# A change to a kernel

A Trainium2 kernel in raw Bass. Each change is traced through the code before it is run; then its result is given, and at the end why.

## The inputs

From the reference program:

~~~python
D_MODEL = 2048
BATCH = 1
SEQ = 256
DEPTH = 1
CONV_CH = 1024
CONV_K = 31
N_HEADS = 8
QK_NOPE = 128
QK_ROPE = 64
V_HEAD = 128
QK_HEAD = QK_NOPE + QK_ROPE
Q_LORA = 768
KV_LORA = 512
ATTN_CH = N_HEADS * V_HEAD
MIX_WIDTH = CONV_CH + ATTN_CH
IN_COLS = 2 * CONV_CH + Q_LORA + KV_LORA + QK_ROPE
ROPE_THETA = 10000.0
Q_BLOCK = 128
D_FF = ((8 * D_MODEL // 3 + 255) // 256) * 256
EPS = 1e-6
MIX_WIDTH_2 = D_MODEL
HEAD_DIM = 128
ATTN_WIDTH = MIX_WIDTH_2 // 2
ATTN_HEADS = ATTN_WIDTH // HEAD_DIM
KV_HEADS = 2
GQA_GROUP = ATTN_HEADS // KV_HEADS
WINDOW = 128
ATTN_BLOCK = 128
GLA_WIDTH = MIX_WIDTH_2 - ATTN_WIDTH
GLA_HEADS = 4
GLA_KEY_WIDTH = GLA_WIDTH // 2
GLA_DK = GLA_KEY_WIDTH // GLA_HEADS
GLA_DV = GLA_WIDTH // GLA_HEADS
GLA_DECAY_RANK = 16
GLA_GATE_NORMALIZER = 16.0
GLA_CHUNK = 64
D_FF_2 = 5632
CONV_WIDTH = 3
NORM_EPS = 1e-6
IN_TOTAL = sum(IN_WIDTHS)
_drawn_inputs = setup_inputs
def setup_inputs(seed=0):
    out = dict(first_inputs(seed))
    for name, value in second_inputs(seed + 1).items():
        if name != "x":
            out[name + "_2"] = value
    return out
def setup_inputs(seed=0):
    import zlib
    import numpy as np
    out = dict(_drawn_inputs(seed))
    spreads = {}
    factors = {'conv_ln_b': 3.958,
     'norm1_g_2': 5.277,
     'attn_q_norm_g_2': 8.0,
     'attn_k_norm_g_2': 8.0,
     'attn_sink_2': 8.0,
     'gla_ba_fwd_2': 7.547,
     'gla_ba_bwd_2': 7.451,
     'gla_out_norm_g_2': 8.0,
     'norm2_g_2': 5.915,
     'conv_b_2': 6.333}
    for name, (base, spread) in spreads.items():
        noise = np.random.default_rng([zlib.crc32(name.encode()), seed]).standard_normal(out[name].shape)
        drawn = base * np.exp(spread * noise) if base else spread * noise
        out[name] = __import__('jax').numpy.asarray(drawn.astype(out[name].dtype))
    for name, factor in factors.items():
        out[name] = (out[name] * factor).astype(out[name].dtype)
    return out
~~~

## The kernel

This version passes the check below. Parts that the changes do not touch are left out, as marked.

~~~python
from contextlib import ExitStack
import numpy as np
import concourse.bass as bass
from concourse import mybir
F32 = mybir.dt.float32
F32R = mybir.dt.float32r
I32 = mybir.dt.int32
ALU = mybir.AluOpType
ACT = mybir.ActivationFunctionType
X = mybir.AxisListType.X
P = 128
SEQ = 256
TOK = SEQ // P
DM = 2048
KD = DM // P
NB = 512
EPS = 1e-6
RING = 4
MASKED = -3.0e38
CONV = 1024
CC = CONV // P
TAPS = 31
HEADS = 8
# ... lines 24 to 26 left out
QC, KVC = QL // P, KVL // P
Z1 = QL + KVL + ROPE
DFF = 5632
FC = DFF // P
FB = DFF // NB
THETA = 10000.0
HD = 128
KVH = 2
GH, DK, DV, RANK, CHUNK = 4, 128, 256, 16, 64
# ... lines 36 to 38 left out
QA, KA, VA, QG, KG, VG, GG, LR = 0, 1024, 1280, 1536, 2048, 2560, 3584, 4608
B2_ORDER = [9, 3, 4, 5, 6, 7, 2, 1, 8, 0]
GLA0, GLA_STEP = 51, 5
# ... lines 42 to 49 stand in the diff
    SHAPES.extend([(kc, width(b)) for b in range(blocks) for kc in tiles])
    return start
IN1_COLS = [(0, 512), (1024, 512), (512, 512), (1536, 512), (2048, 448), (2496, 448), (2944, 448)]
T_IN1 = _phase(7, [2] * 8, lambda b: IN1_COLS[b][1])
# ... lines 54 to 56 left out
T_FF1 = _phase(2 * FB, [2] * 8, lambda b: NB)
DN_TILES = [2] * 20 + [1] * 4
T_DN1 = _phase(4, DN_TILES, lambda b: NB)
T_IN2 = _phase(10, [2] * 8, lambda b: W2)
T_OUT2 = _phase(8, [2] * 4, lambda b: NB)
T_FF2 = _phase(2 * FB, [2] * 8, lambda b: NB)
# ... lines 63 to 67 left out
F_XT1, F_LAT, F_MIX1, F_XT2, F_FF1 = 0, 8, 13, 17, 25
F_XT3 = F_FF1 + 2 * FB
F_MIX2, F_XT4 = F_XT3 + 8, F_XT3 + 16
GAINS = [("pre_mix_norm", KD), ("q_norm", QC), ("kv_norm", KVC), ("conv_b", CC), ("conv_ln_g", CC),
         ("conv_ln_b", CC), ("conv_out_norm", CC), ("attn_out_norm", CC), ("pre_ffn_norm", KD),
         ("norm1_g_2", KD), ("norm2_g_2", KD)]
G_AT, _n = {}, 0
for _name, _k in GAINS:
# ... lines 76 to 81 stand in the diff
        def sb(name, shape, dt=F32):
            return ctx.enter_context(nc.sbuf_tensor(name, shape, dt))
        def overlay(tensors, stay=False):
# ... lines 85 to 93 left out
        x_sb = sb("x_sb", [P, TOK, DM])
# ... lines 95 to 97 left out
        ident = sb("ident", [P, P])
        ones = sb("ones", [P, P])
        gains = sb("gains", [P, G_ROWS])
# ... lines 101 to 109 left out
        invf = sb("invf", [P, 96])
        ss = sb("ss", [P, 64])
        ms = sb("ms", [P, 64])
        rstd = sb("rstd", [P, 64])
# ... lines 114 to 116 left out
        sinkb = sb("sinkb", [P, HEADS])
        decay = sb("decay", [P, 2, GH * NCH])
        y_dn, _, grow_dn = overlay([("y_dn", [P, TOK * DM], F32), ("under_grow", [P, DM], F32), ("grow_dn", [P, DM], F32)])
        hT_hi = sb("hT_hi", [P, KD, SEQ], F32R)
        hT_lo = sb("hT_lo", [P, KD, SEQ], F32R)
        z1, uT, cv, q1, kv1, attn1, qkT, qpeT, att1_s, att1_p, kpe, kpeT = overlay([
# ... lines 123 to 136 left out
        _, y_out = overlay([("under_y", [P, taken], F32), ("y_out", [P, TOK * DM], F32)])
        z2, gb, qT2, kT2, fac, kaT, gqk, gla_g, at_sb = overlay([
# ... lines 139 to 150 left out
        rows, = overlay([("rows", [P, 8, P], F32)])
# ... lines 152 to 155 left out
        ps = ctx.enter_context(nc.psum_tensor("ps", [P, 8, NB], F32))
# ... lines 157 to 163 left out
        hi_ready, lo_ready, tile_used = sem("hi_ready"), sem("lo_ready"), sem("tile_used")
        gemm_free = [sem("gemm_free0"), sem("gemm_free1")]
        tp_ready, tp_hi, tp_free = sem("tp_ready"), sem("tp_hi"), sem("tp_free")
        x_landed, params_landed, late_landed, grow_landed, out_landed = (
            sem("x_landed"), sem("params_landed"), sem("late_landed"), sem("grow_landed"), sem("out_landed"))
        rows_landed = sem("rows_landed")
        ident_ready, consts_ready, masks_ready = sem("ident_ready"), sem("consts_ready"), sem("masks_ready")
        rows_T, gains_ready = sem("rows_T"), sem("gains_ready")
# ... lines 172 to 176 left out
        at_T, at_qk, at_S, at_max, at_exp, at_PT, at_pT, at_PV, at_out = (
# ... lines 178 to 182 left out
        row_sq, row_y, x_new = sem("row_sq"), sem("row_y"), sem("x_new")
# ... lines 184 to 191 left out
        qk_normed, at_sum, half_added = sem("qk_normed"), sem("at_sum"), sem("half_added")
        def chunks(w):
            return w[0].rearrange("(c p) n -> p c n", p=P)
        w_in, w_uq, w_ukv, w_out = chunks(a["w_in"]), chunks(a["w_uq"]), chunks(a["w_ukv"]), chunks(a["w_out"])
        w_gate, w_up, w_down = chunks(a["w_gate"]), chunks(a["w_up"]), chunks(a["w_down"])
        w_in2, w_out2, w_up2, w_down2 = (chunks(a["w_in_2"]), chunks(a["w_out_2"]), chunks(a["w_up_2"]),
# ... lines 198 to 200 left out
        def cols(n, w=NB):
            return bass.ts(n, w)
        def in_sbuf(eng, B, base=0):
            eng.wait_ge(gemm_free[B % 2], base + B // 2 + 1)
# ... lines 205 to 212 left out
        QK_PARTS = [("k", 8, 2, 6, 1), ("qa", 4, 4, 7, 0), ("qb", 0, 4, 9, 0)]
        gb_flat = gb[:].rearrange("p a d n -> p (a d n)")
        ps_flat = ps[:].rearrange("p b n -> p (b n)")
        ss4 = ss[:, 56:64]
        block = ctx.enter_context(nc.Block())
        @block.sync
# ... lines 219 to 224 stand in the diff
                if c0 >= RING:
                    sp.wait_ge(lo_ready, c0 - RING + 1 + step)
                sp.dma_start(raw[:, s, :kc, :width], w[:, k0:k0 + kc, at]).then_inc(raw_landed[s], 16)
            def load_block(c0, step, w, tiles, at):
                k0 = 0
                for n, kc in enumerate(tiles):
                    load(c0 + n, step, w, k0, at)
                    k0 += kc
            def rows_phase(c0, w, tiles):
                T = len(tiles)
# ... lines 235 to 242 stand in the diff
                load_block(T_UKV + 2 * b, 0, w_ukv, [2] * 2, cols(b))
            for half in range(2):
                for n in range(4):
                    for i in range(4):
                        load(T_OUT1 + 16 * half + 4 * n + i, 0, w_out, CC * (1 - half) + 2 * i, cols(n))
# ... lines 248 to 253 left out
            for b, n in enumerate(B2_ORDER):
                load_block(T_IN2 + 8 * b, 0, w_in2, [2] * 8, slice(n * W2, (n + 1) * W2))
            for g in range(16):
# ... lines 257 to 263 stand in the diff
            for n in range(4):
                sp.wait_ge(row_y, 9 + n)
                sp.dma_start(out[0, :, cols(n)].rearrange("(t p) n -> p t n", p=P), x_sb[:, :, cols(n)])\
                  .then_inc(out_landed, 16)
            sp.wait_ge(out_landed, 16 * 4)
# ... lines 269 to 277 left out
        def r_of(tensor, name, lo=0, n=None):
            at, k = R[name]
            return tensor[:, at + lo:at + lo + (k - lo if n is None else n)]
        @block.gpsimd
        def _(pool):
# ... lines 283 to 292 left out
            for at, sign in ((0, 1), (2 * P, 1), (3 * P, -1)):
                step(pool.affine_select(out=masks[:, at:at + P], in_=masks[:, at:at + P], compare_op=ALU.is_ge,
                                        fill=MASKED, base=0, pattern=[[-sign, P]], channel_multiplier=sign))
            for d, (m, c) in enumerate([(-1, 1), (1, -1)]):
                step(pool.affine_select(out=tri[:, d, :], in_=tri[:, d, :], compare_op=ALU.is_ge, fill=0.0,
                                        base=0, pattern=[[c, P]], channel_multiplier=m))
                step(pool.affine_select(out=tri[:, d, 0:CHUNK], in_=tri[:, d, 0:CHUNK], compare_op=ALU.is_ge,
                                        fill=0.0, base=CHUNK - 1, pattern=[[0, CHUNK]], channel_multiplier=-1))
                step(pool.affine_select(out=tri[:, d, CHUNK:P], in_=tri[:, d, CHUNK:P], compare_op=ALU.is_ge,
                                        fill=0.0, base=-CHUNK, pattern=[[0, CHUNK]], channel_multiplier=1))
            step(pool.tensor_copy(gmask[:], tri[:]))
            step(pool.affine_select(out=gmask[:, 1, :], in_=gmask[:, 1, :], compare_op=ALU.is_gt, fill=0.0,
                                    base=0, pattern=[[-1, P]], channel_multiplier=1))
            pool.iota(posf[:, 1, :], pattern=[[P, TOK]], base=0, channel_multiplier=1,
                      allow_small_or_imprecise_dtypes=True).then_inc(masks_ready, 1)
            def conv_pair(g):
                c, base = 4 * g + 2, (TAPS - 1) * g
# ... lines 310 to 324 left out
            def rotate(part):
# ... lines 326 to 328 left out
                x1, x2 = qk[:, :, :, 0:half], qk[:, :, :, half:HD]
# ... lines 330 to 352 left out
        def _(pe):
            def gemm_tile(c0, step, A, k0, banks, start, stop):
                kc, width = SHAPES[c0]
                s = c0 % RING
                pe.wait_ge(lo_ready, c0 + 1 + step)
                for k in range(kc):
                    for t in range(TOK):
                        o = banks(t, width)
                        first, last = start and k == 0, stop and k == kc - 1
                        xh, xl = A[0][:, k0 + k, t * P:(t + 1) * P], A[1][:, k0 + k, t * P:(t + 1) * P]
                        wh, wl = w_hi[:, s, k, :width], w_lo[:, s, k, :width]
                        pe.matmul(o, xh, wh, start=first, stop=False)
                        pe.matmul(o, xh, wl, start=False, stop=False)
                        mm = pe.matmul(o, xl, wh, start=False, stop=last)
                mm.then_inc(tile_used, 1)
            def pair(p):
                return lambda t, width: ps[:, 2 * p + t, :width]
            H = (hT_hi, hT_lo)
            def fill(F, src, n, wait=None):
                if F >= 4:
                    pe.wait_ge(tp_free, F - 3)
                for k in range(2):
                    for t in range(TOK):
                        mm = pe.transpose(ps[:, 4 + F % 4, k * SEQ + t * P:k * SEQ + (t + 1) * P],
                                          src[:, t, (2 * n + k) * P:(2 * n + k + 1) * P], ident[:])
                mm.then_inc(tp_ready, 1)
            def with_fills(c0, F, src, ready, banks):
                for n in range(4):
                    ready(n)
                    fill(F + n, src, n)
                for n in range(8):
                    pe.wait_ge(tp_free, F + n + 1)
                    gemm_tile(c0 + n, 0, H, 2 * n, banks, n == 0, n == 7)
                    if n < 4:
                        ready(n + 4)
# ... lines 388 to 415 stand in the diff
                    pe.wait_ge(tp_free, 8)
                for f in range(2):
# ... lines 418 to 443 left out
            def up_tiles(first, lo, hi):
                for g in range(lo, hi):
# ... lines 446 to 449 left out
                    pe.wait_ge(tp_free, F_LAT + n + 1)
# ... lines 451 to 529 left out
            for g in range(32):
                half, b, i = g // 16, g // 4, g % 4
                if g == 2:
                    pe.wait_ge(conv_tap, TAPS * CC // 2)
                    pe.wait_ge(pool_add, 2 * (TAPS - 1))
                    pe.wait_ge(tp_free, F_MIX1 + 4)
# ... lines 536 to 554 left out
                if g < 4:
                    pe.wait_ge(tp_free, F_MIX1 + i + 1)
# ... lines 557 to 559 left out
            def rows_tiles(c0, step, A, tiles, lo, hi, banks):
                k0 = sum(tiles[:lo])
                for n in range(lo, hi):
                    gemm_tile(c0 + n, step, A, k0, banks, n == 0, n == len(tiles) - 1)
                    k0 += tiles[n]
            def rows_rest(c0, A, tiles):
                T = len(tiles)
# ... lines 567 to 573 stand in the diff
            def ff1_turn(j):
                pe.wait_ge(gemm_free[1], G_FF1 + 1 + j)
                for f in range(2):
                    pe.wait_ge(tp_free, F_FF1 + f - 1 + 2 * j)
# ... lines 578 to 592 left out
            A = (aT_hi, aT_lo)
            pe.wait_ge(gemm_free[0], G_FF1 + FB)
            rows_tiles(T_DN1, 0, A, DN_TILES, 0, 4, pair(0))
            ff1_turn(FB - 1)
            rows_tiles(T_DN1, 0, A, DN_TILES, 4, 20, pair(0))
# ... lines 598 to 604 stand in the diff
                    if n == 0:
                        pe.wait_ge(gemm_free[b % 2], G_IN2 + b // 2)
                    gemm_tile(T_IN2 + g, 0, H, 2 * n, pair(b % 2), n == 0, n == 7)
            in2_tiles(8, 12)
            in_sbuf(pe, 0, G_IN2)
            pe.wait_ge(tp_free, F_XT3 + 8)
# ... lines 611 to 736 left out
            def attn2_S(i):
                g = HEAD_ORDER[i] * KVH // HEADS
                pe.wait_ge(at_qk, HEADS + i // 2 + 1)
                if i == 0:
                    pe.wait_ge(kpe_ready, 5)
                    pe.wait_ge(tp_free, F_MIX2 + 3)
# ... lines 743 to 748 left out
            def attn2_PT(i):
                pe.wait_ge(at_exp, HEADS + i + 1)
                if i == 0:
                    pe.wait_ge(tp_free, F_MIX2 + 4)
# ... lines 753 to 758 left out
            def attn2_PV(i):
                g = HEAD_ORDER[i] * KVH // HEADS
                pe.wait_ge(at_pT, HEADS + i + 1)
                if i >= 1:
                    pe.wait_ge(at_out, HEADS + i)
# ... lines 764 to 769 left out
            def attn2_fill(p):
                pe.wait_ge(at_out, HEADS + 2 * p + 2)
                pe.wait_ge(at_qk, HEADS + min(p + 2, 4))
                pe.wait_ge(tp_free, F_MIX2 + 4 + p)
                for k in range(2):
                    h = HEAD_ORDER[2 * p + k]
                    for t in range(TOK):
# ... lines 777 to 782 stand in the diff
                    gated_fill(80 - MIX_FILL + g)
                if g % 4 == 0 and g // 4 < 4:
# ... lines 785 to 794 left out
                if g < 16:
                    b, i = g // 4, g % 4
                    k0 = CC + 2 * i
                    if g < 4:
                        pe.wait_ge(tp_free, F_MIX2 + i + 1)
                    if i == 0 and b == 1:
                        pe.wait_ge(gemm_free[1], G_FF2)
                    if i == 0 and b >= 2:
                        pe.wait_ge(half_added, b - 1)
# ... lines 804 to 816 stand in the diff
                for c in range(4):
                    for t in range(TOK):
# ... lines 819 to 825 stand in the diff
            ff_tiles(T_FF2 + 8, 0, 1, 4, 8)
            with pe.Fori(1, FB) as j:
                pe.wait_ge(gemm_free[0], G_FF2 + j)
                ff_tiles(T_FF2, 16 * j, 0, 0, 4)
# ... lines 830 to 837 left out
            pe.wait_ge(gemm_free[0], G_FF2 + FB)
            rows_tiles(T_DN2, 0, A, DN_TILES, 0, 4, pair(0))
            pe.wait_ge(ct_free, 2 * FB - 1)
            ff2_turn(FB - 1, 1)
            rows_tiles(T_DN2, 0, A, DN_TILES, 4, 20, pair(0))
            pe.wait_ge(aT_ready, FB)
# ... lines 844 to 846 left out
        def _(act):
            done = [0]
            def split_hi(c0, step):
                kc, width = SHAPES[c0]
                s = c0 % RING
                act.wait_ge(raw_landed[s], landed(c0, step))
                if c0 >= RING:
                    act.wait_ge(tile_used, c0 - RING + 1 + step)
                act.activation(w_hi[:, s, :kc, :width], raw[:, s, :kc, :width], ACT.Copy).then_inc(hi_ready, 1)
            def hi_upto(n):
                for g in range(done[0], n):
                    split_hi(g, 0)
                done[0] = max(done[0], n)
# ... lines 860 to 867 left out
            def fill_hi(F, dst, k, gain=None, bank=None):
                act.wait_ge(tp_ready, F + 1)
                b = 4 + F % 4
                for i in range(2):
                    at = G_AT[gain[0]] + gain[1] + i if gain else None
                    ins = act.activation(dst[:, k + i, :], ps[:, b, i * SEQ:(i + 1) * SEQ], ACT.Copy,
                                         **({"scale": gains[:, at:at + 1]} if gain else {}))
# ... lines 875 to 903 stand in the diff
                hi_upto(n + 1)
            act.wait_ge(x_landed, 16 * TOK)
            for t in range(TOK):
                ins = squares(kv1[:, t, :], x_sb[:, t, :], "x0", t)
            ins.then_inc(sq_done, 1)
            hi_upto(11)
            def scaled(B, gend, dst, name, at, width, func=ACT.Copy, free=True):
                act.wait_ge(tile_used, gend)
# ... lines 912 to 918 left out
            def cu_evac(g):
                for f in range(2):
                    act.wait_ge(cu_ready, 2 * g + f + 1)
                    c = 4 * g + 2 * f
                    act.activation(uT[:, c:c + 2, TAPS - 1:], ps[:, 6 + f, :].rearrange("p (c s) -> p c s", c=2),
                                   ACT.Copy).then_inc(cu_free, 1)
# ... lines 925 to 939 left out
            def z1_block(b):
                act.wait_ge(tile_used, T_IN1 + 8 * (b + 5))
                for t in range(TOK):
                    ins = act.activation(z1[:, t, b * 448:(b + 1) * 448], ps[:, 2 * (b % 2) + t, :448], ACT.Copy,
                                         scale=r_of(rstd, "x0", t, 1))
# ... lines 945 to 1035 left out
            def y_squares(n):
# ... lines 1037 to 1041 left out
                ins.then_inc(row_sq, 1)
# ... lines 1043 to 1045 left out
            def row_squares(c_end, step, n, y):
                act.wait_ge(tile_used, c_end + step)
                for t in range(TOK):
# ... lines 1049 to 1056 stand in the diff
            def with_fills(c0, F, gain):
                hi_upto(c0 + 4)
                for n in range(4):
                    fill_hi(F + n, hT_hi, 2 * n, (gain, 2 * n))
                for n in range(4, 8):
# ... lines 1062 to 1068 stand in the diff
                for t in range(TOK):
                    ins = act.activation(gate_s[:, t, :], ps[:, t, :], ACT.Silu, scale=r_of(rstd, "x1", t, 1))
                ins.then_inc(gemm_free[0], 1)
            def turn_hi(j):
                for f in range(2):
                    act.wait_ge(tp_ready, F_FF1 + f + 1 + 2 * j)
                    act.activation(aT_hi_flat[:, bass.ts(2 * j + f, 2 * SEQ)], ps[:, 4 + f, :], ACT.Copy).then_inc(tp_hi, 1)
# ... lines 1076 to 1089 left out
            act.dma_start(grow_dn[:], a["post_ffn_norm"].to_broadcast([P, DM])).then_inc(grow_landed, 16)
# ... lines 1091 to 1099 left out
            act.wait_ge(row_y, 8)
            for i, name in enumerate(("attn_q_norm_g_2", "attn_k_norm_g_2")):
                act.dma_start(gqk[:, i, :], a[name].to_broadcast([P, HD])).then_inc(late_landed, 16)
            act.dma_start(gla_g[:], a["gla_out_norm_g_2"].to_broadcast([P, DV])).then_inc(late_landed, 16)
            for d, name in enumerate(("fwd", "bwd")):
# ... lines 1105 to 1111 stand in the diff
                act.wait_ge(tile_used, T_IN2 + 8 * (p + 1))
                for t in range(TOK):
                    ins = act.activation(z2[:, t, n * W2:(n + 1) * W2], ps[:, 2 * (p % 2) + t, :W2], ACT.Copy,
                                         scale=r_of(rstd, "x2", t, 1))
# ... lines 1116 to 1122 left out
            act.activation(lrT[0:RANK].rearrange("p d s -> p (d s)"), ps[0:RANK, 4, :], ACT.Copy).then_inc(gl_act, 1)
            hi_upto(T_IN2 + 19)
            z2_block(1)
            act.wait_ge(gl_mm, 2)
            for d in range(2):
# ... lines 1128 to 1134 stand in the diff
            hi_upto(T_IN2 + 31)
            act.wait_ge(gl_mm, 3)
            for d in range(2):
                for i in range(2):
                    ins = act.activation(gb[:, 1, d, i * NB:(i + 1) * NB], ps[:, 4 + 2 * d + i, :], ACT.Copy)
# ... lines 1140 to 1144 left out
            for i in range(2):
                act.activation(qT2[:, 2 * i:2 * i + 2, :], ps[:, 4 + i, :].rearrange("p (h s) -> p h s", h=2), ACT.Copy,
                               scale=float(DK) ** -0.5)
# ... lines 1148 to 1150 left out
            for d in range(2):
# ... lines 1152 to 1158 left out
                act.activation(fac[:, d, 3], dd[1], ACT.Exp, scale=-S16).then_inc(fac_exp, 1)
# ... lines 1160 to 1162 left out
            def part_squares(part):
# ... lines 1164 to 1168 left out
                base = (0, 4, 0)[part]
# ... lines 1170 to 1215 left out
            for g in range(32):
# ... lines 1217 to 1221 left out
                if g % 4 == 2 and g // 4 < 4:
# ... lines 1223 to 1226 left out
                    act.activation(att2_q[:, p % 2].rearrange("p k s -> p (k s)"), ps[:, 4, :], ACT.Copy).then_inc(at_qk, 1)
                if g == 4:
                    part_squares(2)
                if g % 2 == 1:
                    i = (g - 5) // 2
                    if 0 <= i < HEADS:
# ... lines 1233 to 1235 left out
                        act.activation(att2_p[:, i % 2].rearrange("p k s -> p (k s)"), ps[:, 6, :], ACT.Copy).then_inc(at_pT, 1)
# ... lines 1237 to 1250 left out
                if g % 2 == 0 and 0 <= i < HEADS:
# ... lines 1252 to 1254 left out
                    for t in range(TOK):
                        ins = act.activation(z2[:, t, h * HD:(h + 1) * HD],
                                             ps[:, 7, e * SEQ + t * HD:e * SEQ + (t + 1) * HD], ACT.Copy,
                                             scale=asum[:, e, 1, t:t + 1])
                    ins.then_inc(at_out, 1)
# ... lines 1260 to 1268 stand in the diff
                for t in range(TOK):
                    ins = act.activation(raw_s[:, t, :], ps[:, 2 * half + t, :], ACT.Copy, scale=r_of(rstd, "x3", t, 1))
                ins.then_inc(gemm_free[half], 1)
# ... lines 1272 to 1322 left out
        def _(dve):
            done = [0]
            count = [0]
            def split_lo(c0, step):
                kc, width = SHAPES[c0]
# ... lines 1328 to 1331 left out
            def lo_upto(n):
                for g in range(done[0], n):
                    split_lo(g, 0)
                done[0] = max(done[0], n)
# ... lines 1336 to 1342 left out
            def fill_lo(F, hi, lo, k, gain=None):
                dve.wait_ge(tp_hi, F + 1)
                b = 4 + F % 4
                for i in range(2):
                    src = ps[:, b, i * SEQ:(i + 1) * SEQ]
                    h = hi[:, k + i, :].bitcast(F32)
                    if gain:
                        at = G_AT[gain[0]] + gain[1] + i
                        ins = dve.scalar_tensor_tensor(out=lo[:, k + i, :], in0=src, scalar=gains[:, at:at + 1],
                                                       in1=h, op0=ALU.mult, op1=ALU.subtract)
                    else:
                        ins = dve.tensor_tensor(lo[:, k + i, :], src, h, ALU.subtract)
                ins.then_inc(tp_free, 1)
            def mean_sq(name, width, src=None):
                dve.tensor_scalar(r_of(ms, name), r_of(ss, name) if src is None else src, 1.0 / width, EPS, ALU.mult,
                                  ALU.add).then_inc(ms_ready, 1)
# ... lines 1359 to 1361 left out
            for n in range(4):
                if n == 0:
                    dve.wait_ge(gains_ready, 1)
# ... lines 1365 to 1371 left out
            lo_upto(12)
            TWO_PI = 2.0 * np.pi
            C1 = 6.28125
            C2 = float(np.float32(np.round((TWO_PI - C1) * 2 ** 21) / 2 ** 21))
# ... lines 1376 to 1382 stand in the diff
            tt = [trig_t[:, i, :].rearrange("p (t n) -> p t n", t=TOK) for i in range(4)]
            for t in range(TOK):
                dve.tensor_scalar(tt[0][:, t, 0:32], invf[:, 0:32], posf[:, 0, t:t + 1], None, ALU.mult)
                ins = dve.tensor_scalar(tt[0][:, t, 32:96], invf[:, 32:96], posf[:, 1, t:t + 1], None, ALU.mult)
# ... lines 1387 to 1402 left out
            dve.tensor_scalar(tt[2], tt[1], -1.0, float(np.pi / 2), ALU.mult, ALU.add).then_inc(trig_arg, 1)
            tap = [0]
            def taps(n):
# ... lines 1406 to 1449 left out
            def rope(dst, src, half, heads, at, tmp, sem_done):
                x1, x2 = src[:, :, :, 0:half], src[:, :, :, half:2 * half]
# ... lines 1452 to 1531 left out
            def conv_half(n):
                dve.wait_ge(tile_used, T_OUT1 + 16 + 4 * (n + 1))
# ... lines 1534 to 1539 left out
            def times_gain(n):
                dve.wait_ge(row_sq, n + 1)
                y = y_out[:, 2 * n * NB:(2 * n + 2) * NB].rearrange("p (t n) -> p t n", t=TOK)
                dve.tensor_tensor(y, y, grow_out[:, cols(n)].unsqueeze(1).to_broadcast([P, TOK, NB]),
                                  ALU.mult).then_inc(row_y, 1)
            dve.wait_ge(grow_landed, 16)
            for n in range(4):
                lo_upto(T_OUT1 + 16 + 4 * n + 6)
# ... lines 1548 to 1585 stand in the diff
            dve.wait_ge(rstd_ready, r_count("x1"))
            def product(j):
                dve.wait_ge(gemm_free[0], G_FF1 + 1 + j)
                dve.wait_ge(tile_used, T_FF1 + 16 + 16 * j)
                for t in range(TOK):
                    ins = dve.scalar_tensor_tensor(out=prod_s[:, t, :], in0=ps[:, 2 + t, :], scalar=r_of(rstd, "x1", t, 1),
                                                   in1=gate_s[:, t, :], op0=ALU.mult, op1=ALU.mult)
# ... lines 1593 to 1595 left out
            def turn_lo(j):
                for f in range(2):
                    dve.wait_ge(tp_hi, F_FF1 + f + 1 + 2 * j)
                    dve.tensor_tensor(aT_lo_flat[:, bass.ts(2 * j + f, 2 * SEQ)], ps[:, 4 + f, :],
                                      aT_hi_flat[:, bass.ts(2 * j + f, 2 * SEQ)].bitcast(F32),
                                      ALU.subtract).then_inc(tp_free, 1)
# ... lines 1602 to 1609 left out
            product(FB - 1)
            lo_upto(T_DN1 + 7)
            turn_lo(FB - 1)
            lo_upto(T_DN1 + 24)
# ... lines 1614 to 1630 stand in the diff
                    g = gb[:, 0, d, t * NB:(t + 1) * NB]
                    ins = dve.scalar_tensor_tensor(out=g, in0=ps[:, 4 + 2 * d + t, :], scalar=0.0, in1=g,
                                                   op0=ALU.min, op1=ALU.subtract)
# ... lines 1634 to 1683 left out
            def part_norm(part):
                name, h0, n, _, gain = QK_PARTS[part]
# ... lines 1686 to 1730 left out
            def split_rest(F, pair_at, bank):
                dve.wait_ge(tp_hi, F + 1)
                dve.tensor_tensor(hT_lo[:, 2 * pair_at:2 * pair_at + 2, :], ps[:, bank, :].rearrange("p (c s) -> p c s", c=2),
                                  hT_hi[:, 2 * pair_at:2 * pair_at + 2, :].bitcast(F32), ALU.subtract).then_inc(tp_free, 1)
            def half_add(end, b, sem_done):
                dve.wait_ge(tile_used, end)
                x = x_sb[:, :, cols(b)]
                p = 2 * (b % 2)
                dve.tensor_tensor(x, ps[:, p:p + 2, :], x, ALU.add).then_inc(sem_done, 1)
            for g in range(32):
# ... lines 1741 to 1744 left out
                if g % 2 == 1 and 0 <= i < HEADS:
                    e, h = i % 2, HEAD_ORDER[i]
                    dve.wait_ge(at_S, HEADS + i + 1)
                    if i >= 2:
                        dve.wait_ge(at_out, HEADS + i - 1)
# ... lines 1750 to 1765 left out
                if g % 4 == 1 and 0 <= (g - 9) // 4 < 4:
                    p = (g - 9) // 4
                    split_rest(F_MIX2 + 4 + p, PAIR_ORDER[p], 4)
# ... lines 1769 to 1788 stand in the diff
            def taps2(j, half):
                dst = cg if half == 0 else cval
# ... lines 1791 to 1812 left out
            def hidden_lo(j):
                dve.wait_ge(aT_hi_ready, j + 1)
                dve.tensor_tensor(aT_lo_flat[:, bass.ts(j, 4 * SEQ)], cg[:].rearrange("p c s -> p (c s)"),
                                  aT_hi_flat[:, bass.ts(j, 4 * SEQ)].bitcast(F32), ALU.subtract).then_inc(aT_ready, 1)
# ... lines 1817 to 1859 left out
~~~

## The check

Each version is built for the chip and then run in the instruction-level simulator with its race detector on. The run must end, and the outputs must be finite and agree with the reference within bounds. A version can fail by a data race, a semaphore race, a deadlock, NaN or inf, wrong values, a read of memory that it has not written, or a refusal by the build. The simulator fills memory that was never written with NaN and refuses most reads of bytes that still belong to an earlier tile. The race detector takes semaphore waits and drains, with what follows from them, as order. Queue order serves between TensorE's matmuls and transposes, except in the row-tile case below; on another engine it does not order a compute instruction's write after an earlier compute instruction's read, whatever the distance. It also counts as data races, when nothing orders them, two engines on one PSUM bank and 32-partition quadrant, reads included; two matmuls from different row tiles of one tiling mode into one bank and quadrant; and two Pool instructions in which different Q7 cores both read or both write the same 16 partitions, the cores being counted from each operand's start partition. A wait on an engine's compute instruction covers its earlier compute instructions. Most reads of SBUF or PSUM bytes last written under another tensor's name are refused, padding included.

## Change 1, to the kernel above

~~~diff
--- before.py
+++ after.py
@@ -42,8 +42,9 @@
 MIX_FILL = 78
 HEAD_ORDER = [4, 5, 6, 7, 0, 1, 2, 3]
 PAIR_ORDER = [2, 3, 0, 1]
-OUT2_TILES = ([(0, i) for i in range(3)] + [(1, i) for i in range(3)] + [(0, 3), (1, 3)]
-              + [(2, i) for i in range(4)] + [(3, i) for i in range(4)])
+OUT2_TILES = ([(2, i) for i in range(3)] + [(3, i) for i in range(3)] + [(2, 3), (3, 3)]
+              + [(0, i) for i in range(4)] + [(1, i) for i in range(4)])
+XT4_ORDER = [4, 5, 6, 7, 0, 1, 2, 3]
 SHAPES = []
 def _phase(blocks, tiles, width):
     start = len(SHAPES)
@@ -76,6 +77,7 @@
     G_AT[_name] = _n
     _n += _k
 G_ROWS = _n
+SMALL = len(GAINS) - 1 + 9
 def build(nc, a, out):
     ctx = ExitStack()
     with ctx:
@@ -219,6 +221,22 @@
         def _(sp):
             for t in range(TOK):
                 sp.dma_start(x_sb[:, t, :], a["x"][0, t * P:(t + 1) * P, :]).then_inc(x_landed, 16)
+            def small_loads():
+                n = 0
+                for name, k in GAINS[1:]:
+                    sp.dma_start(rows[n:n + k, 0, :], a[name].rearrange("o (c p) -> (o c) p", p=P)).then_inc(params_landed, 16)
+                    n += k
+                taps = a["conv_w"][0].rearrange("k (c p) -> (k c) p", p=P)
+                sp.dma_start(rows[:, 1, :], taps[0:P, :]).then_inc(params_landed, 16)
+                sp.dma_start(rows[0:TAPS * CC - P, 2, :], taps[P:TAPS * CC, :]).then_inc(params_landed, 16)
+                for k in range(3):
+                    sp.dma_start(rows[0:2 * FC, 3 + k, :], a["conv_w_2"][0, k:k + 1, :].rearrange("o (c p) -> (o c) p", p=P))\
+                      .then_inc(params_landed, 16)
+                sp.dma_start(rows[0:2 * FC, 6, :], a["conv_b_2"].rearrange("o (c p) -> (o c) p", p=P)).then_inc(params_landed, 16)
+                sp.dma_start(invf[:], a["inv_freq"].to_broadcast([P, 96])).then_inc(params_landed, 16)
+                sp.dma_start(kpe[:, 0, 0:TOK].bitcast(I32), a["positions"].rearrange("o (t p) -> p (o t)", p=P),
+                             allow_slow_non_contiguous=True).then_inc(params_landed, 16)
+                sp.dma_start(sinkb[:], a["attn_sink_2"].to_broadcast([P, HEADS])).then_inc(params_landed, 16)
             def load(c0, step, w, k0, at):
                 kc, width = SHAPES[c0]
                 s = c0 % RING
@@ -235,8 +253,14 @@
                 load_block(c0, 0, w, tiles, cols(0))
                 with sp.Fori(1, 4) as n:
                     load_block(c0, n * T, w, tiles, cols(n))
+            for n in range(RING):
+                load(T_IN1 + n, 0, w_in, 2 * n, slice(0, NB))
+            small_loads()
+            for n in range(RING, 8):
+                load(T_IN1 + n, 0, w_in, 2 * n, slice(0, NB))
             for b, (n0, width) in enumerate(IN1_COLS):
-                load_block(T_IN1 + 8 * b, 0, w_in, [2] * 8, slice(n0, n0 + width))
+                if b > 0:
+                    load_block(T_IN1 + 8 * b, 0, w_in, [2] * 8, slice(n0, n0 + width))
             for b in range(3):
                 load_block(T_UQ + 3 * b, 0, w_uq, [2] * 3, cols(b))
             for b in range(4):
@@ -257,7 +281,10 @@
                 load(T_OUT2 + g, 0, w_out2, CC + 2 * (g % 4), cols(g // 4))
             for g, (b, i) in enumerate(OUT2_TILES):
                 load(T_OUT2 + 16 + g, 0, w_out2, 2 * PAIR_ORDER[i], cols(b))
-            with sp.Fori(0, FB) as j:
+            for n in range(8):
+                load(T_FF2 + n, 0, w_up2, 2 * XT4_ORDER[n], cols(0))
+            load_block(T_FF2 + 8, 0, w_up2, [2] * 8, cols(FB))
+            with sp.Fori(1, FB) as j:
                 load_block(T_FF2, 16 * j, w_up2, [2] * 8, cols(j))
                 load_block(T_FF2 + 8, 16 * j, w_up2, [2] * 8, cols(j + FB))
             rows_phase(T_DN2, w_down2, DN_TILES)
@@ -388,28 +415,29 @@
                         fill(F + n + 4, src, n + 4)
             pe.wait_ge(ident_ready, 1)
             pe.wait_ge(consts_ready, 1)
-            pe.wait_ge(rows_landed, 16 * len(GAINS))
-            mm = pe.transpose(ps[:, 0, 0:G_ROWS], rows[0:G_ROWS, 0, :], ident[0:G_ROWS, 0:G_ROWS])
-            mm.then_inc(rows_T, 1)
+            pe.wait_ge(rows_landed, 16)
+            pe.transpose(ps[:, 0, 0:KD], rows[0:KD, 7, :], ident[0:KD, 0:KD]).then_inc(rows_T, 1)
             pe.wait_ge(x_landed, 16 * TOK)
-            def x0_ready(n):
-                pass
             for n in range(4):
                 fill(F_XT1 + n, x_sb, n)
-            pe.wait_ge(params_landed, 16 * 9)
-            pe.transpose(ps[:, 2, 0:P], rows[:, 1, :], ident[:])
-            pe.transpose(ps[:, 2, P:TAPS * CC], rows[0:TAPS * CC - P, 2, :],
-                         ident[0:TAPS * CC - P, 0:TAPS * CC - P]).then_inc(rows_T, 1)
-            for n in range(4):
-                mm = pe.transpose(ps[:, 3, n * 2 * FC:(n + 1) * 2 * FC], rows[0:2 * FC, 3 + n, :],
-                                  ident[0:2 * FC, 0:2 * FC])
-            mm.then_inc(rows_T, 1)
-            pe.wait_ge(gains_ready, 3)
+            pe.wait_ge(gains_ready, 1)
             for n in range(8):
                 pe.wait_ge(tp_free, F_XT1 + n + 1)
                 gemm_tile(T_IN1 + n, 0, H, 2 * n, pair(0), n == 0, n == 7)
                 if n < 4:
                     fill(F_XT1 + n + 4, x_sb, n + 4)
+                if n == 4:
+                    pe.wait_ge(params_landed, 16 * SMALL)
+                    k = G_ROWS - KD
+                    pe.transpose(ps[:, 2, NB - k:NB], rows[0:k, 0, :], ident[0:k, 0:k])
+                    pe.transpose(ps[:, 2, 0:P], rows[:, 1, :], ident[:])
+                    pe.transpose(ps[:, 2, P:TAPS * CC], rows[0:TAPS * CC - P, 2, :],
+                                 ident[0:TAPS * CC - P, 0:TAPS * CC - P]).then_inc(rows_T, 1)
+                    for i in range(4):
+                        mm = pe.transpose(ps[:, 3, i * 2 * FC:(i + 1) * 2 * FC], rows[0:2 * FC, 3 + i, :],
+                                          ident[0:2 * FC, 0:2 * FC])
+                    mm.then_inc(rows_T, 1)
+            pe.wait_ge(gains_ready, 3)
             def cu_fills(g):
                 pe.wait_ge(u_ready, g + 1)
                 if g == 0:
@@ -567,7 +595,7 @@
                 with pe.Fori(1, 4) as n:
                     rows_tiles(c0, n * T, A, tiles, 0, T, lambda t, width: ps_flat[:, bass.ts(2 * n + t, NB)])
             def x_ready(base):
-                return lambda n: pe.wait_ge(x_new, base + n // 2 + 1)
+                return lambda n: pe.wait_ge(x_new, base + n + 1)
             def ff_tiles(c0, step, p, lo, hi):
                 for n in range(lo, hi):
                     gemm_tile(c0 + n, step, H, 2 * n, pair(p), n == 0, n == 7)
@@ -598,7 +626,7 @@
             pe.wait_ge(tp_free, F_XT3)
             rows_tiles(T_DN1, 0, A, DN_TILES, 20, 24, pair(0))
             rows_rest(T_DN1, A, DN_TILES)
-            with_fills(T_IN2, F_XT3, x_sb, x_ready(4), pair(0))
+            with_fills(T_IN2, F_XT3, x_sb, x_ready(8), pair(0))
             def in2_tiles(lo, hi):
                 for g in range(lo, hi):
                     b, n = divmod(g, 8)
@@ -777,6 +805,12 @@
                         mm = pe.transpose(ps[:, 4, k * SEQ + t * P:k * SEQ + (t + 1) * P],
                                           z2[:, t, h * HD:(h + 1) * HD], ident[:])
                 mm.then_inc(tp_ready, 1)
+            def x4_fill(n):
+                pe.wait_ge(x_new, 16 + n // 2 + 1)
+                if n == 0:
+                    pe.wait_ge(tp_free, F_XT4)
+                    pe.wait_ge(at_out, 2 * HEADS)
+                fill(F_XT4 + n, x_sb, XT4_ORDER[n])
             pe.wait_ge(gemm_free[0], G_FF2)
             for g in range(32):
                 if g < MIX_FILL + 4 - 80:
@@ -804,13 +838,15 @@
                 else:
                     b, i = OUT2_TILES[g - 16]
                     k0 = 2 * PAIR_ORDER[i]
-                    if b == 0:
+                    if b == 2:
                         pe.wait_ge(tp_free, F_MIX2 + 4 + i + 1)
                     if i == 0:
-                        if b < 2:
-                            pe.wait_ge(half_added, b + 3)
+                        if b >= 2:
+                            pe.wait_ge(half_added, b + 1)
                         else:
-                            pe.wait_ge(x_new, 8 + b - 1)
+                            pe.wait_ge(x_new, 16 + b + 1)
+                if 27 <= g < 31:
+                    x4_fill(g - 27)
                 gemm_tile(T_OUT2 + g, 0, H, k0, pair(b % 2), i == 0, i == 3)
             def ff2_turn(j, half):
                 pe.wait_ge(gemm_free[half], G_FF2 + 1 + j)
@@ -819,7 +855,11 @@
                         mm = pe.transpose(ps[:, 4 + 2 * half + c // 2, (c % 2) * SEQ + t * P:(c % 2) * SEQ + (t + 1) * P],
                                           raw_s[:, t, c * P:(c + 1) * P], ident[:])
                 mm.then_inc(ct_ready, 1)
-            with_fills(T_FF2, F_XT4, x_sb, lambda n: pe.wait_ge(x_new, 12), pair(0))
+            for n in range(8):
+                pe.wait_ge(tp_free, F_XT4 + n + 1)
+                gemm_tile(T_FF2 + n, 0, H, 2 * XT4_ORDER[n], pair(0), n == 0, n == 7)
+                if n < 4:
+                    x4_fill(n + 4)
             ff_tiles(T_FF2 + 8, 0, 1, 0, 4)
             pe.wait_ge(tp_free, F_XT4 + 8)
             ff2_turn(0, 0)
@@ -875,29 +915,15 @@
                 ins.then_inc(tp_hi, 1)
             def squares(out, in_, name, at):
                 return act.activation(out, in_, ACT.Square, accum_out=r_of(ss, name, at, 1))
-            n = 0
-            for name, k in GAINS:
-                act.dma_start(rows[n:n + k, 0, :], a[name].rearrange("o (c p) -> (o c) p", p=P)).then_inc(rows_landed, 16)
-                n += k
-            taps = a["conv_w"][0].rearrange("k (c p) -> (k c) p", p=P)
-            act.dma_start(rows[:, 1, :], taps[0:P, :]).then_inc(params_landed, 16)
-            act.dma_start(rows[0:TAPS * CC - P, 2, :], taps[P:TAPS * CC, :]).then_inc(params_landed, 16)
-            for k in range(3):
-                act.dma_start(rows[0:2 * FC, 3 + k, :], a["conv_w_2"][0, k:k + 1, :].rearrange("o (c p) -> (o c) p", p=P))\
-                   .then_inc(params_landed, 16)
-            act.dma_start(rows[0:2 * FC, 6, :], a["conv_b_2"].rearrange("o (c p) -> (o c) p", p=P)).then_inc(params_landed, 16)
-            act.dma_start(invf[:], a["inv_freq"].to_broadcast([P, 96])).then_inc(params_landed, 16)
-            act.dma_start(kpe[:, 0, 0:TOK].bitcast(I32), a["positions"].rearrange("o (t p) -> p (o t)", p=P),
-                          allow_slow_non_contiguous=True)\
-               .then_inc(params_landed, 16)
-            act.dma_start(sinkb[:], a["attn_sink_2"].to_broadcast([P, HEADS])).then_inc(params_landed, 16)
+            act.dma_start(rows[0:KD, 7, :], a["pre_mix_norm"].rearrange("o (c p) -> (o c) p", p=P)).then_inc(rows_landed, 16)
             act.wait_ge(rows_T, 1)
-            act.activation(gains[:], ps[:, 0, 0:G_ROWS], ACT.Copy).then_inc(gains_ready, 1)
+            act.activation(gains[:, 0:KD], ps[:, 0, 0:KD], ACT.Copy).then_inc(gains_ready, 1)
             act.wait_ge(gains_ready, 1)
             for n in range(8):
                 fill_hi(F_XT1 + n, hT_hi, 2 * n, ("pre_mix_norm", 2 * n))
-                if n == 3:
+                if n == 6:
                     act.wait_ge(rows_T, 2)
+                    act.activation(gains[:, KD:G_ROWS], ps[:, 2, NB - G_ROWS + KD:NB], ACT.Copy)
                     act.activation(convw[:], ps[:, 2, 0:TAPS * CC], ACT.Copy).then_inc(gains_ready, 1)
                     act.wait_ge(rows_T, 3)
                     act.activation(conv2[:].rearrange("p k c -> p (k c)"), ps[:, 3, 0:8 * FC], ACT.Copy).then_inc(gains_ready, 1)
@@ -1049,8 +1075,8 @@
                     ins = act.activation(y[:, bass.ts(2 * n + t, NB)], ps_flat[:, bass.ts(2 * n + t, NB)], ACT.Square,
                                          accum_out=ss4[:, bass.ts(4 * t + n, 1)])
                 ins.then_inc(row_sq, 1)
-            def x_squares(base, junk, name):
-                act.wait_ge(x_new, base + 4)
+            def x_squares(end, junk, name):
+                act.wait_ge(x_new, end)
                 for t in range(TOK):
                     ins = squares(junk(t), x_sb[:, t, :], name, t)
                 ins.then_inc(sq_done, 1)
@@ -1062,7 +1088,7 @@
                     fill_hi(F + n, hT_hi, 2 * n, (gain, 2 * n))
                     hi_upto(c0 + n + 1)
             with_fills(T_FF1, F_XT2, "pre_ffn_norm")
-            x_squares(0, lambda t: y_out[:, t * DM:(t + 1) * DM], "x1")
+            x_squares(8, lambda t: y_out[:, t * DM:(t + 1) * DM], "x1")
             act.wait_ge(rstd_ready, r_count("x1"))
             def silu1(j):
                 act.wait_ge(tile_used, T_FF1 + 8 + 16 * j)
@@ -1105,7 +1131,7 @@
                 act.dma_start(wa2[0:RANK, d, :], a[f"gla_wa2_{name}_2"][0]).then_inc(late_landed, 16)
                 act.dma_start(wa2[RANK:RANK + 1, d, :], a[f"gla_ba_{name}_2"]).then_inc(late_landed, 16)
             with_fills(T_IN2, F_XT3, "norm1_g_2")
-            x_squares(4, lambda t: fac[:, t].rearrange("p a h s -> p (a h s)")[:, 0:DM], "x2")
+            x_squares(16, lambda t: fac[:, t].rearrange("p a h s -> p (a h s)")[:, 0:DM], "x2")
             act.wait_ge(rstd_ready, r_count("x2"))
             def z2_block(p):
                 n = B2_ORDER[p]
@@ -1128,7 +1154,9 @@
                 for t in range(TOK):
                     g = gb[:, 0, d, t * NB:(t + 1) * NB]
                     step(act.activation(g, ps[:, 4 + 2 * d + t, :], ACT.Abs))
+            hi_upto(T_IN2 + 20)
             step(act.activation(gb[:, 0], gb[:, 0], ACT.Exp, scale=-1.0))
+            hi_upto(T_IN2 + 21)
             act.activation(gb[:, 0], gb[:, 0], ACT.Ln, bias=1.0).then_inc(gl_act, 1)
             hi_upto(T_IN2 + 27)
             z2_block(2)
@@ -1260,9 +1288,15 @@
                 if g % 4 == 1 and 0 <= (g - 9) // 4 < 4:
                     p = (g - 9) // 4
                     split_copy(F_MIX2 + 4 + p, PAIR_ORDER[p], 4)
+                if g >= 29:
+                    fill_hi(F_XT4 + g - 29, hT_hi, 2 * XT4_ORDER[g - 29], ("norm2_g_2", 2 * XT4_ORDER[g - 29]))
                 hi_upto(T_OUT2 + g + 1)
-            with_fills(T_FF2, F_XT4, "norm2_g_2")
-            x_squares(8, lambda t: y_out[:, t * DM:(t + 1) * DM], "x3")
+            for n in range(3, 8):
+                if n >= 4:
+                    act.wait_ge(tile_used, T_FF2)
+                fill_hi(F_XT4 + n, hT_hi, 2 * XT4_ORDER[n], ("norm2_g_2", 2 * XT4_ORDER[n]))
+                hi_upto(T_FF2 + n + 1)
+            x_squares(20, lambda t: y_out[:, t * DM:(t + 1) * DM], "x3")
             act.wait_ge(rstd_ready, r_count("x3"))
             def copy2(j, half):
                 act.wait_ge(tile_used, T_FF2 + 8 + 8 * half + 16 * j)
@@ -1376,7 +1410,7 @@
             C3 = float(np.float32(TWO_PI - C1 - C2))
             ROUND = 12582912.0
             PI_IN = 3.1415925
-            dve.wait_ge(params_landed, 16 * 9)
+            dve.wait_ge(params_landed, 16 * SMALL)
             dve.wait_ge(masks_ready, 1)
             dve.wait_ge(gains_ready, 3)
             step(dve.tensor_copy(posf[:, 0, :], kpe[:, 0, 0:TOK].bitcast(I32)))
@@ -1548,38 +1582,37 @@
                 conv_half(n)
                 if n > 0:
                     times_gain(n - 1)
-            def row_scale(base, n, y, grow, scale):
+            def row_scale(base, n, y, grow):
                 dve.wait_ge(row_sq, base + 1 + n)
                 for t in range(TOK):
-                    ins = dve.scalar_tensor_tensor(out=y[:, bass.ts(2 * n + t, NB)], in0=ps_flat[:, bass.ts(2 * n + t, NB)],
-                                                   scalar=r_of(rstd, scale, t, 1) if scale else 1.0,
-                                                   in1=grow[:, cols(n)], op0=ALU.mult, op1=ALU.mult)
+                    ins = dve.tensor_tensor(
+                        y[:, bass.ts(n, 2 * NB)].rearrange("p (k t c) -> p k t c", k=2, t=TOK)[:, :, t, :],
+                        ps_flat[:, bass.ts(2 * n + t, NB)].rearrange("p (k c) -> p k c", k=2),
+                        grow[:, cols(n)].rearrange("p (k c) -> p k c", k=2), ALU.mult)
                 ins.then_inc(row_y, 1)
-            def new_x(name, y, c_next, between=None):
-                if between:
-                    dve.wait_ge(row_sq, 4)
+            def new_x(name, y, c_next, F, gain, between=None):
+                lo_upto(c_next + 2)
                 step(dve.tensor_reduce(r_of(ss, name), ss4.rearrange("p (t n) -> p t n", t=TOK), X, ALU.add))
                 mean_sq(name, DM)
                 if between:
                     between()
-                    dve.wait_ge(row_y, 4)
-                lo_upto(c_next + 1)
                 dve.wait_ge(rstd_ready, r_count(name))
-                for n in range(4):
-                    for t in range(TOK):
-                        ins = dve.scalar_tensor_tensor(out=x_sb[:, t, cols(n)], in0=y[:, bass.ts(2 * n + t, NB)],
-                                                       scalar=r_of(rstd, name, t, 1), in1=x_sb[:, t, cols(n)],
-                                                       op0=ALU.mult, op1=ALU.add)
-                    ins.then_inc(x_new, 1)
-            def with_fills(c0, F, gain):
-                for n in range(4):
-                    fill_lo(F + n, hT_hi, hT_lo, 2 * n, (gain, 2 * n))
-                    lo_upto(c0 + n + 1)
-                for n in range(4, 8):
-                    fill_lo(F + n, hT_hi, hT_lo, 2 * n, (gain, 2 * n))
-                    lo_upto(c0 + n + 1)
-            new_x("out1", y_out, T_FF1, lambda: times_gain(3))
-            with_fills(T_FF1, F_XT2, "pre_ffn_norm")
+                for n in range(10):
+                    if n < 8:
+                        for t in range(TOK):
+                            x = x_sb[:, t, n * 2 * P:(n + 1) * 2 * P]
+                            ins = dve.scalar_tensor_tensor(out=x, in0=y(t, n), scalar=r_of(rstd, name, t, 1), in1=x,
+                                                           op0=ALU.mult, op1=ALU.add)
+                        ins.then_inc(x_new, 1)
+                    if n >= 2:
+                        fill_lo(F + n - 2, hT_hi, hT_lo, 2 * n - 4, (gain, 2 * n - 4))
+                        lo_upto(c_next + n)
+            def last_gain():
+                times_gain(3)
+                dve.wait_ge(row_y, 4)
+            dve.wait_ge(row_sq, 4)
+            new_x("out1", lambda t, n: y_out[:, (n - n % 2 + t) * NB + n % 2 * 2 * P:][:, 0:2 * P], T_FF1,
+                  F_XT2, "pre_ffn_norm", last_gain)
             dve.wait_ge(sq_done, 4)
             mean_sq("x1", DM)
             lo_upto(T_FF1 + 16)
@@ -1614,17 +1647,16 @@
             dve.wait_ge(grow_landed, 32)
             with dve.Fori(1, 4) as n:
                 lo_tiles(T_DN1, 24 * n, 0, 3)
-                row_scale(4, n - 1, y_dn, grow_dn, None)
+                row_scale(4, n - 1, y_dn, grow_dn)
                 lo_tiles(T_DN1, 24 * n, 3, 24)
             done[0] = T_IN2
-            row_scale(4, 3, y_dn, grow_dn, None)
+            row_scale(4, 3, y_dn, grow_dn)
             dve.wait_ge(row_y, 8)
             dve.memset(lrT[:], 1.0).then_inc(consts_ready, 1)
-            new_x("dn1", y_dn, T_IN2)
-            with_fills(T_IN2, F_XT3, "norm1_g_2")
+            new_x("dn1", lambda t, n: y_dn[:, (2 * n + t) * 2 * P:(2 * n + t + 1) * 2 * P], T_IN2, F_XT3, "norm1_g_2")
             dve.wait_ge(sq_done, 5)
             mean_sq("x2", DM)
-            lo_upto(T_IN2 + 20)
+            lo_upto(T_IN2 + 21)
             dve.wait_ge(gl_act, 2)
             for d in range(2):
                 for t in range(TOK):
@@ -1769,20 +1801,26 @@
                 if g % 4 == 2 and 1 <= g // 4 <= 4:
                     half_add(T_OUT2 + 4 * (g // 4), g // 4 - 1, half_added)
                 if g == 24:
-                    half_add(T_OUT2 + 23, 0, x_new)
+                    half_add(T_OUT2 + 23, 2, x_new)
                 if g == 26:
-                    half_add(T_OUT2 + 24, 1, x_new)
+                    half_add(T_OUT2 + 24, 3, x_new)
                 if g == 30:
-                    half_add(T_OUT2 + 28, 2, x_new)
+                    half_add(T_OUT2 + 28, 0, x_new)
+                if g >= 29:
+                    fill_lo(F_XT4 + g - 29, hT_hi, hT_lo, 2 * XT4_ORDER[g - 29], ("norm2_g_2", 2 * XT4_ORDER[g - 29]))
                 lo_upto(T_OUT2 + g + 1)
-            half_add(T_OUT2 + 32, 3, x_new)
+            fill_lo(F_XT4 + 3, hT_hi, hT_lo, 2 * XT4_ORDER[3], ("norm2_g_2", 2 * XT4_ORDER[3]))
+            lo_upto(T_FF2 + 1)
+            half_add(T_OUT2 + 32, 1, x_new)
             def row_add(c_end, step_, n, sem_done):
                 dve.wait_ge(tile_used, c_end + step_)
                 for t in range(TOK):
                     ins = dve.tensor_tensor(x_sb[:, t, cols(n)], ps_flat[:, bass.ts(2 * n + t, NB)], x_sb[:, t, cols(n)],
                                             ALU.add)
                 ins.then_inc(sem_done, 1)
-            with_fills(T_FF2, F_XT4, "norm2_g_2")
+            for n in range(4, 8):
+                lo_upto(T_FF2 + n - 1)
+                fill_lo(F_XT4 + n, hT_hi, hT_lo, 2 * XT4_ORDER[n], ("norm2_g_2", 2 * XT4_ORDER[n]))
             dve.wait_ge(sq_done, 10)
             mean_sq("x3", DM)
             lo_upto(T_FF2 + 16)
~~~

### Trace

1. Hunks, in order.
   - `OUT2_TILES` starts with blocks 2 and 3. `XT4_ORDER` and `SMALL = len(GAINS) - 1 + 9` are added.
   - Small loads move from the ACT queue to SP, onto `params_landed`. `pre_mix_norm` goes alone into `rows[0:KD, 7, :]` on `rows_landed`. SP loads the first IN1 block and the first FF2 tiles separately.
   - PE splits the gain transpose: banks 0, 2 and 3, with the last two at n == 4.
   - `x_ready` waits per fill, with bases 0 and 8. The new `x4_fill` runs at g 27..30 and in the FF2 loop.
   - ACT copies the remaining gains at n == 6. `x_squares` takes end counts 8, 16 and 20. Extra `hi_upto` calls sit between the gate activations.
   - DVE: `row_scale` changes layout. `new_x` now steps 256 columns at a time and contains the lo fills with `lo_upto(c_next + n)`. The OUT2 adds are reordered.

2. Small loads. Ten gains, two taps, three conv_w_2, one conv_b_2, invf, positions and sink make 19, and SMALL = 11 - 1 + 9 = 19. G_ROWS = 16 + 6 + 4 + 5*8 + 3*16 = 114, so k = 98. Bank 2 holds 414..511 beside taps 0..247. Bank 3 ends at 352. ACT reads `NB - G_ROWS + KD` = 414, the same start. The shift of rows matches, since `q_norm` sits at 16 in `gains`.

3. Can the IN1 start stall? PE at n == 4 needs lo tile 4 (hi from ACT after its fill 4) and then transposes. ACT at n == 6 needs fill 6, which PE issued after tile 2, and then `rows_T` 2 and 3. PE's tile 5 wants tp_free for fill 5, issued before ACT reaches 6. Tiles 4..7 load with waits on lo_ready 1..4, and the small loads wait on nothing. Banks 2 and 3 are not touched by tiles 0..7, which use `pair(0)`. No cycle there.

4. Layouts. `y_out` keeps block b as (t, 512). The lambda start `(n - n % 2 + t) * NB + n % 2 * 256` gives 2b*512 + t*512 plus the half, which matches. `row_scale` writes block n as (k, t, c), so chunk m = 2n + k starts at (2m + t)*256, as the dn1 lambda reads.

5. x_new counts. out1 gives 8, dn1 brings it to 16, and the four OUT2 adds to 20. `x_ready(8)` asks 9..16; `x_squares` asks 8, 16 and 20; `x4_fill` asks 17, 17, 18, 18, 19, 19, 20, 20. `XT4_ORDER` 4,5,6,7 reads blocks 2 and 3, which are added first. These agree.

6. Now the last trips of `new_x`. n = 0, 1 only write x. n = 2 does `fill_lo(F + 0)` and `lo_upto(c_next + 2)`, a no-op after the opening call. n = 3 splits tile c_next + 2. n = 8 does fill 6 and splits tile c_next + 7. n = 9 does `fill_lo(F + 7)` and `lo_upto(c_next + 9)`, which splits tile c_next + 8, the first tile of the next block. The removed `with_fills` stopped at `lo_upto(c0 + 8)`, so tile c0 + 7 was its last.

7. Is the hi half of tile c_next + 8 produced in time? ACT's `with_fills` does `hi_upto(c0 + 4)`, four fills, then for n = 4..7 `fill_hi` and `hi_upto(c0 + n + 1)`. Its last is `hi_upto(c0 + 8)`, leaving hi_ready at T_FF1 + 8. Then `x_squares(8, ...)` passes once x_new is 8 and increments `sq_done`. Next comes `act.wait_ge(rstd_ready, r_count("x1"))`, with no `hi_upto` between.

8. Could ACT have split that tile earlier? `split_hi(c0 + 8)` waits `tile_used >= c0 + 5`, meaning tiles c0..c0+4 are multiplied. Those tiles need tp_free for the XT2 fills, which follow ACT's own fills in this call. So it cannot precede them, and the explicit loop does not include it.

9. Who satisfies ACT's wait? The rstd of x1 needs `mean_sq("x1", DM)`, which DVE issues only after `new_x` returns and `dve.wait_ge(sq_done, 4)`. DVE is inside `new_x`, at `split_lo(T_FF1 + 8)`. The wait line of `split_lo` and the producer of rstd are left out. Still, lo is raw minus hi, and `hi_ready` is what each ACT split increments, so this split needs T_FF1 + 9. DVE waits for ACT's hi; ACT waits for an rstd that needs DVE's later mean. ACT and DVE queues are strict FIFO by the Trainium skill's TensorE page, so neither can go past its wait. A skipped hi_ready wait would instead be a race, but the design does not suggest one.

10. Could another engine free it? PE can finish tiles c0..c0+7, since lo up to c0 + 7 is done, and SP can load tile c0 + 8. Neither raises hi_ready or supplies the mean. The cycle stands on every schedule. The dn1 call repeats it: `lo_upto(T_IN2 + 9)` against ACT's `hi_upto(T_IN2 + 8)` and its wait for `r_count("x2")`.

11. OUT2. Tile (2,0) waits half_added 3 and (3,0) waits 4, freeing pairs 0 and 1. Tiles (0,0) and (1,0) wait x_new 17 and 18, which are the adds of blocks 2 and 3. ACT fills 0..3 write chunks 8..15, while tiles 16..31 read chunks 0..7. ACT fills from 4 on wait `tile_used, T_FF2`. This place closes.

12. FF2 for comparison: DVE's last splits before `mean_sq("x3")` reach T_FF2 + 5, while ACT goes to T_FF2 + 7 before its rstd wait. There DVE stays behind ACT, unlike in `new_x`. The gate section adds hi tiles T_IN2 + 19 and + 20 on ACT before DVE's `lo_upto(T_IN2 + 21)` needs them, so the bound was matched there.

13. Weighing: counts, layouts and the OUT2 reordering hold. The one fault is certain and comes at the first `new_x`, on its tenth trip. DVE would wait for hi of tile T_FF1 + 8 while ACT waits for the rstd of x1. The forecast is a hang; the residual doubt is the unprinted body of `split_lo` and of the rstd producer.

Verdict before the run: it deadlocks (chance of passing: 5 in 100).

### Result

The version deadlocked.

~~~text
DeadlockException: Deadlock detected!
simulate(): machine quiescent with 53 timeline(s) still parked — deadlock:
  core 0 I-10575: parked on SemWait { wait: SyncWait { sync_type: semaphore, id: 104, ant_name: Some("hi_ready"), wait_mode: sem_ge_imm, wait_value: Some(114), wait_reg: None }, receive_overhead_ns: 7 }
  core 0 I-1404: parked on SemWait { wait: SyncWait { sync_type: semaphore, id: 126, ant_name: Some("ms_ready"), wait_mode: sem_ge_imm, wait_value: Some(7), wait_reg: None }, receive_overhead_ns: 35 }
[cut]
~~~

## Trying a fix

Steps 6 to 10 found it. T_FF1 is 105 if the left-out phases hold 9, 8 and 32 tiles, so the `hi_ready` 114 wait is DVE's split of T_FF1 + 8. The `ms_ready` 7 wait is likely Pool's, for the rstd of x1. The bound must stop at c_next + 8 in both `new_x` calls.

~~~diff
--- before.py
+++ after.py
@@ -1607,5 +1607,5 @@
                     if n >= 2:
                         fill_lo(F + n - 2, hT_hi, hT_lo, 2 * n - 4, (gain, 2 * n - 4))
-                        lo_upto(c_next + n)
+                        lo_upto(c_next + min(n, 8))
             def last_gain():
                 times_gain(3)
~~~

The tenth trip now splits nothing, so DVE reaches the mean of x1, and of x2, with only the eight tiles whose hi halves ACT makes before its rstd wait. Trips 3 to 8 keep their lead of one tile, and each hi follows a fill whose x_new is already counted. The later `lo_upto` calls take up the ninth tile. The risk lies further on: the dn1 opening split before its mean, the gate splits up to T_IN2 + 21, and the OUT2 part, all beside left-out lines. Chance of passing: 84 in 100.

The patched version passed the check.

The run confirms that both `new_x` calls, the gate splits and the OUT2 part pass together; the patched version was not run on a chip. The patch cures the fault and gives up only the split of a ninth tile before the mean. One forecast clause is too wide: "each hi follows a fill" fails for tiles c_next + 2 and c_next + 3, whose hi halves come ahead of the fills.

## Why change 1 failed

The deciding rule comes from the code and the message: neither queue passes a wait that only its partner's later instruction can satisfy. The Trainium skill's TensorE page gives ACT and DVE strict FIFO queues, so a chip would hang too (not run). Before the change, DVE's fill loop and ACT's ended at the same tile bound.

The trace in hindsight. The forecast was right, and steps 6 to 9 decided it. Step 1 is wrong on one bank: the gains are transposed into banks 0 and 2 only, and bank 3 takes the `conv_w_2` and `conv_b_2` rows, as it did before the change; nothing in the verdict rests on that. Step 9 rested on the left-out wait line of `split_lo` and the left-out rstd producer. The message settles the first, and its `ms_ready` entry likely shows the second. Step 10 named a repeat in the dn1 call. The failing run stopped before it, and the patched version does not have it, since the repaired line serves both calls.

To carry over. When a split loop on one engine is merged with a longer, shifted loop, work out its bound on the last trip and compare it with how far the partner engine gets before that partner waits on something the first engine issues later.
